# Second half of the final layer norm: PSUM pools for the shift tiles, the tile pairs finished on the PE, and the pacing of the scale steps

A Trainium2 kernel in Tile, reviewed for correctness before it was run.

## The reference

~~~python
import jax, jax.numpy as jnp
from jax import lax
import numpy as np
D_MODEL = 2048
BATCH = 1
SEQ = 512
DEPTH = 2
N_MIXERS = 2
BLOCK = 128
NEG_INF = -1e30
RMS_EPS = 1e-6
FOX_HEAD_DIM = 64
FOX_HEADS = D_MODEL // FOX_HEAD_DIM
FOX_WIDTH = FOX_HEADS * FOX_HEAD_DIM
FOX_IN = 4 * FOX_WIDTH + FOX_HEADS
SWA_HEAD_DIM = 64
SWA_Q_HEADS = D_MODEL // SWA_HEAD_DIM
SWA_KV_HEADS = SWA_Q_HEADS // 8
SWA_GROUP = SWA_Q_HEADS // SWA_KV_HEADS
SWA_WINDOW = 128
SWA_WIDTH = SWA_Q_HEADS * SWA_HEAD_DIM
SWA_KV_WIDTH = SWA_KV_HEADS * SWA_HEAD_DIM
SWA_IN = 2 * SWA_WIDTH + 2 * SWA_KV_WIDTH
ROPE_THETA = 500000.0
ROT_DIM = SWA_HEAD_DIM // 4
N_FOX_LAYERS = (DEPTH + 1) // 2
N_SWA_LAYERS = DEPTH // 2
def rmsnorm(x, g):
    x32 = x.astype(jnp.float32)
    y = x32 * lax.rsqrt(jnp.mean(x32 * x32, axis=-1, keepdims=True) + RMS_EPS)
    return (y * g.astype(jnp.float32)).astype(x.dtype)
def partial_rope(x, pos):
    half = ROT_DIM // 2
    inv_freq = ROPE_THETA ** (-jnp.arange(half, dtype=jnp.float32) / half)
    ang = pos[:, None] * inv_freq[None, :]
    cos = jnp.cos(ang)[None, :, None, :]
    sin = jnp.sin(ang)[None, :, None, :]
    x32 = x.astype(jnp.float32)
    x1, x2 = x32[..., :half], x32[..., half:ROT_DIM]
    rot = jnp.concatenate([x1 * cos - x2 * sin, x2 * cos + x1 * sin], axis=-1)
    return jnp.concatenate([rot.astype(x.dtype), x[..., ROT_DIM:]], axis=-1)
def fox_attention(q, k, v, log_f):
    B, S, H, d = q.shape
    nb = S // BLOCK
    scale = d ** -0.5
    c = jnp.cumsum(log_f, axis=1).transpose(0, 2, 1)
    kf = k.astype(jnp.float32)
    key_pos = jnp.arange(S)
    qb = q.reshape(B, nb, BLOCK, H, d).transpose(1, 0, 2, 3, 4)
    cb = c.reshape(B, H, nb, BLOCK).transpose(2, 0, 1, 3)
    def one_block(args):
        qi, ci, i = args
        s = jnp.einsum('bqhd,bkhd->bhqk', qi.astype(jnp.float32), kf) * scale
        s = s + ci[..., None] - c[:, :, None, :]
        qpos = i * BLOCK + jnp.arange(BLOCK)
        mask = key_pos[None, :] <= qpos[:, None]
        s = jnp.where(mask[None, None], s, NEG_INF)
        p = jax.nn.softmax(s, axis=-1).astype(v.dtype)
        return jnp.einsum('bhqk,bkhd->bqhd', p, v)
    out = lax.map(one_block, (qb, cb, jnp.arange(nb)))
    return out.transpose(1, 0, 2, 3, 4).reshape(B, S, H * d)
def swa_attention(q, k, v, sinks):
    B, S = q.shape[:2]
    nb = S // BLOCK
    scale = SWA_HEAD_DIM ** -0.5
    qb = q.reshape(B, nb, BLOCK, SWA_KV_HEADS, SWA_GROUP, SWA_HEAD_DIM)
    def band(t):
        tp = jnp.pad(t, ((0, 0), (BLOCK, 0), (0, 0), (0, 0)))
        tp = tp.reshape(B, nb + 1, BLOCK, SWA_KV_HEADS, SWA_HEAD_DIM)
        return jnp.concatenate([tp[:, :-1], tp[:, 1:]], axis=2)
    kw, vw = band(k), band(v)
    s = jnp.einsum('bnqhgd,bnkhd->bnhgqk', qb.astype(jnp.float32), kw.astype(jnp.float32)) * scale
    t_loc = jnp.arange(BLOCK)[:, None]
    j_loc = jnp.arange(2 * BLOCK)[None, :]
    diff = t_loc + BLOCK - j_loc
    key_abs = (jnp.arange(nb)[:, None, None] - 1) * BLOCK + j_loc[None]
    mask = (diff >= 0)[None] & (diff < SWA_WINDOW)[None] & (key_abs >= 0)
    s = jnp.where(mask[None, :, None, None], s, NEG_INF)
    sink = sinks.astype(jnp.float32).reshape(SWA_KV_HEADS, SWA_GROUP)[None, None, :, :, None, None]
    m = jnp.maximum(jnp.max(s, axis=-1, keepdims=True), sink)
    e = jnp.exp(s - m)
    denom = jnp.sum(e, axis=-1, keepdims=True) + jnp.exp(sink - m)
    p = (e / denom).astype(v.dtype)
    o = jnp.einsum('bnhgqk,bnkhd->bnqhgd', p, vw)
    return o.reshape(B, S, SWA_WIDTH)
def first_inputs(seed: int = 0) -> dict:
    key = jax.random.key(seed)
    ks = jax.random.split(key, 10)
    x = jax.random.normal(ks[0], (BATCH, SEQ, D_MODEL), jnp.float32)
    norm_g = 1.0 + 0.02 * jax.random.normal(ks[1], (DEPTH, D_MODEL), jnp.float32)
    fox_w_in = jax.random.normal(ks[2], (N_FOX_LAYERS, D_MODEL, FOX_IN), jnp.float32) * D_MODEL ** -0.5
    fox_b_f = (jnp.linspace(1.0, 6.0, FOX_HEADS, dtype=jnp.float32)[None, :]
               + 0.1 * jax.random.normal(ks[3], (N_FOX_LAYERS, FOX_HEADS), jnp.float32))
    fox_w_out = jax.random.normal(ks[4], (N_FOX_LAYERS, FOX_WIDTH, D_MODEL), jnp.float32) * FOX_WIDTH ** -0.5
    swa_w_in = jax.random.normal(ks[5], (N_SWA_LAYERS, D_MODEL, SWA_IN), jnp.float32) * D_MODEL ** -0.5
    swa_sinks = 0.5 * jax.random.normal(ks[6], (N_SWA_LAYERS, SWA_Q_HEADS), jnp.float32)
    swa_w_out = jax.random.normal(ks[7], (N_SWA_LAYERS, SWA_WIDTH, D_MODEL), jnp.float32) * SWA_WIDTH ** -0.5
    final_g = 1.0 + 0.02 * jax.random.normal(ks[8], (D_MODEL,), jnp.float32)
    return {"x": x, "norm_g": norm_g, "fox_w_in": fox_w_in, "fox_b_f": fox_b_f,
            "fox_w_out": fox_w_out, "swa_w_in": swa_w_in, "swa_sinks": swa_sinks,
            "swa_w_out": swa_w_out, "final_g": final_g}
def first_block(x, norm_g, fox_w_in, fox_b_f, fox_w_out, swa_w_in, swa_sinks, swa_w_out, final_g):
    B, S, _ = x.shape
    pos = jnp.arange(S, dtype=jnp.float32)
    for i in range(DEPTH):
        h = rmsnorm(x, norm_g[i])
        j = i // N_MIXERS
        if i % N_MIXERS == 0:
            p = h @ fox_w_in[j]
            W = FOX_WIDTH
            q = p[..., :W].reshape(B, S, FOX_HEADS, FOX_HEAD_DIM)
            k = p[..., W:2 * W].reshape(B, S, FOX_HEADS, FOX_HEAD_DIM)
            v = p[..., 2 * W:3 * W].reshape(B, S, FOX_HEADS, FOX_HEAD_DIM)
            gate = p[..., 3 * W:4 * W]
            log_f = jax.nn.log_sigmoid(p[..., 4 * W:].astype(jnp.float32) + fox_b_f[j].astype(jnp.float32))
            y = fox_attention(q, k, v, log_f)
            w_out = fox_w_out[j]
        else:
            p = h @ swa_w_in[j]
            WQ, WK = SWA_WIDTH, SWA_KV_WIDTH
            q = p[..., :WQ].reshape(B, S, SWA_Q_HEADS, SWA_HEAD_DIM)
            k = p[..., WQ:WQ + WK].reshape(B, S, SWA_KV_HEADS, SWA_HEAD_DIM)
            v = p[..., WQ + WK:WQ + 2 * WK].reshape(B, S, SWA_KV_HEADS, SWA_HEAD_DIM)
            gate = p[..., WQ + 2 * WK:]
            q = partial_rope(q, pos)
            k = partial_rope(k, pos)
            y = swa_attention(q, k, v, swa_sinks[j])
            w_out = swa_w_out[j]
        y = y * jax.nn.silu(gate)
        x = x + y @ w_out
    return rmsnorm(x, final_g)
DEPTH_2 = 1
CHUNK = 64
D_RWKV = D_MODEL // 2
D_HGRN = D_MODEL - D_RWKV
RWKV_HEAD = 64
RWKV_HEADS = D_RWKV // RWKV_HEAD
DECAY_RANK = max(32, int(round(1.8 * D_RWKV ** 0.5 / 32)) * 32)
A_RANK = max(32, int(round(1.8 * D_RWKV ** 0.5 / 32)) * 32)
VRES_RANK = max(32, int(round(1.3 * D_RWKV ** 0.5 / 32)) * 32)
HGRN_EXPAND = 128
HGRN_HEADS = D_HGRN // HGRN_EXPAND
HGRN_HEAD_V = D_HGRN // HGRN_HEADS
RWKV_COLS = 4 * D_RWKV + DECAY_RANK + A_RANK
HGRN_COLS = 4 * D_HGRN
IN_COLS = RWKV_COLS + HGRN_COLS
ALPHA = (2 * DEPTH_2) ** 0.25
BETA = (8 * DEPTH_2) ** -0.25
LN_EPS = 1e-5
GN_EPS = 64e-5
RMS_EPS_2 = 1e-5
LB_FLOOR = 1e-30
def _heads(t, n):
    return t.reshape(t.shape[:-1] + (-1, n))
def _layer_norm(x, w, b):
    x = x.astype(jnp.float32)
    mu = jnp.mean(x, -1, keepdims=True)
    var = jnp.mean(jnp.square(x - mu), -1, keepdims=True)
    return (x - mu) * lax.rsqrt(var + LN_EPS) * w + b
def _token_shift(y, mu):
    y_prev = jnp.pad(y, ((0, 0), (1, 0), (0, 0)))[:, :-1]
    return y + mu * (y_prev - y)
def _rwkv7_scan(r, w, k, v, a_vec, b_vec):
    Bsz, T, H, N = r.shape
    def step(S, inp):
        r_t, w_t, k_t, v_t, a_t, b_t = inp
        sa = jnp.einsum('bhij,bhj->bhi', S, a_t)
        S = S * w_t[:, :, None, :] + sa[..., None] * b_t[:, :, None, :] + v_t[..., None] * k_t[:, :, None, :]
        return S, jnp.einsum('bhij,bhj->bhi', S, r_t)
    S0 = jnp.zeros((Bsz, H, N, N), jnp.float32)
    xs = tuple(jnp.moveaxis(t, 1, 0) for t in (r, w, k, v, a_vec, b_vec))
    _, o = lax.scan(step, S0, xs)
    return jnp.moveaxis(o, 0, 1)
def _rwkv7_branch(rw, v_first, w0, w_up, a0, a_up, k_k, k_a, r_k, gn_w, gn_b, v_mix):
    r, k, v, z, wd, ad = jnp.split(
        rw, [D_RWKV, 2 * D_RWKV, 3 * D_RWKV, 4 * D_RWKV, 4 * D_RWKV + DECAY_RANK], axis=-1)
    w_raw = w0 + jnp.tanh(wd) @ w_up
    decay = jnp.exp(-jnp.exp(-jax.nn.softplus(-w_raw) - 0.5))
    a = jax.nn.sigmoid(a0 + ad @ a_up)
    if v_mix is None:
        v_first = v
    else:
        v0, v_down, v_up = v_mix
        v = v + (v_first - v) * jax.nn.sigmoid(v0 + (v @ v_down) @ v_up)
    kk = _heads(k * k_k, RWKV_HEAD)
    kk = kk / jnp.maximum(jnp.sqrt(jnp.sum(kk * kk, -1, keepdims=True)), 1e-12)
    k = k * (1.0 + (a - 1.0) * k_a)
    rh, kh, vh = _heads(r, RWKV_HEAD), _heads(k, RWKV_HEAD), _heads(v, RWKV_HEAD)
    ah = _heads(a, RWKV_HEAD)
    o = _rwkv7_scan(rh, _heads(decay, RWKV_HEAD), kh, vh, -kk, kk * ah)
    mu = jnp.mean(o, -1, keepdims=True)
    var = jnp.mean(jnp.square(o - mu), -1, keepdims=True)
    o = (o - mu) * lax.rsqrt(var + GN_EPS) * _heads(gn_w, RWKV_HEAD) + _heads(gn_b, RWKV_HEAD)
    o = o + jnp.sum(rh * kh * _heads(r_k, RWKV_HEAD), -1, keepdims=True) * vh
    return o.reshape(rw.shape[:-1] + (D_RWKV,)) * jax.nn.silu(z), v_first
def _hgrn2_chunkwise(q, log_f, k, i):
    Bsz, T, H, DK = q.shape
    DV = i.shape[-1]
    NC = T // CHUNK
    def to_chunks(t):
        return jnp.moveaxis(t.reshape(Bsz, NC, CHUNK, H, t.shape[-1]), 1, 0)
    causal = jnp.tril(jnp.ones((CHUNK, CHUNK), bool))[None, :, :, None, None]
    def step(S, inp):
        q_c, lf_c, k_c, i_c = inp
        b = jnp.cumsum(lf_c, axis=1)
        diff = b[:, :, None] - b[:, None, :]
        decay = jnp.where(causal, jnp.exp(jnp.where(causal, diff, 0.0)), 0.0)
        att = jnp.einsum('btshd,bshd->btsh', q_c[:, :, None] * decay, k_c)
        o_intra = jnp.einsum('btsh,bshv->bthv', att, i_c)
        o_inter = jnp.einsum('bthd,bhdv->bthv', q_c * jnp.exp(b), S)
        b_last = b[:, -1]
        k_dec = k_c * jnp.exp(b_last[:, None] - b)
        S = S * jnp.exp(b_last)[..., None] + jnp.einsum('bshd,bshv->bhdv', k_dec, i_c)
        return S, o_intra + o_inter
    S0 = jnp.zeros((Bsz, H, DK, DV), jnp.float32)
    _, o = lax.scan(step, S0, (to_chunks(q), to_chunks(log_f), to_chunks(k), to_chunks(i)))
    return jnp.moveaxis(o, 0, 1).reshape(Bsz, T, H, DV)
def _hgrn2_branch(hg, lb, g_norm_w):
    q, f_raw, i_in, z = jnp.split(hg, 4, axis=-1)
    q = jax.nn.silu(q)
    log_lb = jnp.log(jnp.maximum(lb, LB_FLOOR))
    log_f = jnp.logaddexp(log_lb, jnp.log1p(-lb) + jax.nn.log_sigmoid(f_raw))
    k = (1.0 - lb) * jax.nn.sigmoid(-f_raw)
    o = _hgrn2_chunkwise(_heads(q, HGRN_EXPAND), _heads(log_f, HGRN_EXPAND),
                         _heads(k, HGRN_EXPAND), _heads(i_in, HGRN_HEAD_V))
    o = o * lax.rsqrt(jnp.mean(o * o, -1, keepdims=True) + RMS_EPS_2)
    return o.reshape(hg.shape[:-1] + (D_HGRN,)) * g_norm_w * jax.nn.silu(z)
def second_inputs(seed: int = 0) -> dict:
    key = jax.random.key(seed)
    ks = jax.random.split(key, 24)
    L, L1 = DEPTH_2, DEPTH_2 - 1
    def nrm(k, shape, s):
        return s * jax.random.normal(k, shape, jnp.float32)
    x = nrm(ks[0], (BATCH, SEQ, D_MODEL), 1.0)
    col_scale = jnp.concatenate([
        jnp.ones((2 * D_RWKV,), jnp.float32), jnp.full((D_RWKV,), BETA, jnp.float32),
        jnp.ones((D_RWKV + DECAY_RANK + A_RANK,), jnp.float32),
        jnp.ones((2 * D_HGRN,), jnp.float32), jnp.full((D_HGRN,), BETA, jnp.float32),
        jnp.ones((D_HGRN,), jnp.float32)])
    w_in = nrm(ks[1], (L, D_MODEL, IN_COLS), D_MODEL ** -0.5) * col_scale
    shift_mu = jax.random.uniform(ks[2], (L, RWKV_COLS), jnp.float32)
    ramp = (jnp.arange(D_RWKV, dtype=jnp.float32) / (D_RWKV - 1)) ** 0.85
    w_decay0 = -6.0 + 5.0 * ramp + nrm(ks[3], (L, D_RWKV), 0.1)
    w_decay_up = nrm(ks[4], (L, DECAY_RANK, D_RWKV), 0.3 * DECAY_RANK ** -0.5)
    a0 = nrm(ks[5], (L, D_RWKV), 0.1)
    a_up = nrm(ks[6], (L, A_RANK, D_RWKV), 0.3 * A_RANK ** -0.5)
    k_k = 0.85 + nrm(ks[7], (L, D_RWKV), 0.05)
    k_a = 1.0 + nrm(ks[8], (L, D_RWKV), 0.05)
    r_k = nrm(ks[9], (L, D_RWKV), 0.1)
    ln_x_w = 1.0 + nrm(ks[10], (L, D_RWKV), 0.05)
    ln_x_b = nrm(ks[11], (L, D_RWKV), 0.02)
    v_mix0 = 1.0 + nrm(ks[12], (L1, D_RWKV), 0.1)
    v_mix_down = nrm(ks[13], (L1, D_RWKV, VRES_RANK), D_RWKV ** -0.5)
    v_mix_up = nrm(ks[14], (L1, VRES_RANK, D_RWKV), 0.3 * VRES_RANK ** -0.5)
    lb_logits = nrm(ks[15], (L, D_HGRN), 0.5)
    g_norm_w = 1.0 + nrm(ks[16], (L, D_HGRN), 0.05)
    w_out = nrm(ks[17], (L, D_MODEL, D_MODEL), BETA * D_MODEL ** -0.5)
    ln_w = 1.0 + nrm(ks[18], (L, D_MODEL), 0.05)
    ln_b = nrm(ks[19], (L, D_MODEL), 0.02)
    return {"x": x, "w_in": w_in, "shift_mu": shift_mu, "w_decay0": w_decay0,
            "w_decay_up": w_decay_up, "a0": a0, "a_up": a_up, "k_k": k_k, "k_a": k_a,
            "r_k": r_k, "ln_x_w": ln_x_w, "ln_x_b": ln_x_b, "v_mix0": v_mix0,
            "v_mix_down": v_mix_down, "v_mix_up": v_mix_up, "lb_logits": lb_logits,
            "g_norm_w": g_norm_w, "w_out": w_out, "ln_w": ln_w, "ln_b": ln_b}
def second_block(x, w_in, shift_mu, w_decay0, w_decay_up, a0, a_up, k_k, k_a, r_k, ln_x_w, ln_x_b,
              v_mix0, v_mix_down, v_mix_up, lb_logits, g_norm_w, w_out, ln_w, ln_b):
    out_dtype = x.dtype
    lb_sm = jax.nn.softmax(lb_logits.astype(jnp.float32), axis=0)
    lower_bounds = jnp.cumsum(lb_sm, axis=0) - lb_sm[0]
    h = x.astype(jnp.float32)
    v_first = None
    for l in range(DEPTH_2):
        proj = jnp.einsum('btd,dc->btc', h, w_in[l].astype(jnp.float32))
        rw = _token_shift(proj[..., :RWKV_COLS], shift_mu[l])
        hg = proj[..., RWKV_COLS:]
        v_mix = None if l == 0 else (v_mix0[l - 1], v_mix_down[l - 1], v_mix_up[l - 1])
        o_rwkv, v_first = _rwkv7_branch(rw, v_first, w_decay0[l], w_decay_up[l], a0[l], a_up[l],
                                        k_k[l], k_a[l], r_k[l], ln_x_w[l], ln_x_b[l], v_mix)
        o_hgrn = _hgrn2_branch(hg, lower_bounds[l], g_norm_w[l])
        y = jnp.einsum('btc,cd->btd', jnp.concatenate([o_rwkv, o_hgrn], axis=-1), w_out[l])
        h = _layer_norm(ALPHA * h + y, ln_w[l], ln_b[l])
    return h.astype(out_dtype)
def setup_inputs(seed=0):
    out = dict(first_inputs(seed))
    for name, value in second_inputs(seed + 1).items():
        if name != "x":
            out[name + "_2"] = value
    return out
def reference(
    x, norm_g, fox_w_in, fox_b_f, fox_w_out, swa_w_in, swa_sinks, swa_w_out, final_g, w_in_2,
    shift_mu_2, w_decay0_2, w_decay_up_2, a0_2, a_up_2, k_k_2, k_a_2, r_k_2, ln_x_w_2, ln_x_b_2,
    v_mix0_2, v_mix_down_2, v_mix_up_2, lb_logits_2, g_norm_w_2, w_out_2, ln_w_2, ln_b_2,
):
    x = first_block(
        x, norm_g, fox_w_in, fox_b_f, fox_w_out, swa_w_in, swa_sinks, swa_w_out, final_g,
    )
    return second_block(
        x, w_in_2, shift_mu_2, w_decay0_2, w_decay_up_2, a0_2, a_up_2, k_k_2, k_a_2, r_k_2,
        ln_x_w_2, ln_x_b_2, v_mix0_2, v_mix_down_2, v_mix_up_2, lb_logits_2, g_norm_w_2,
        w_out_2, ln_w_2, ln_b_2,
    )
_drawn_inputs = setup_inputs
def setup_inputs(seed=0):
    import zlib
    import numpy as np
    out = dict(_drawn_inputs(seed))
    spreads = {}
    factors = {'norm_g': 6.604,
     'swa_sinks': 34.329,
     'final_g': 2.683,
     'w_decay_up_2': 8.0,
     'a0_2': 7.577,
     'a_up_2': 2.82,
     'k_k_2': 45.332,
     'k_a_2': 6.186,
     'ln_x_w_2': 20.57,
     'ln_x_b_2': 47.664,
     'g_norm_w_2': 15.595,
     'ln_b_2': 2.809}
    for name, (base, spread) in spreads.items():
        noise = np.random.default_rng([zlib.crc32(name.encode()), seed]).standard_normal(out[name].shape)
        drawn = base * np.exp(spread * noise) if base else spread * noise
        out[name] = __import__('jax').numpy.asarray(drawn.astype(out[name].dtype))
    for name, factor in factors.items():
        out[name] = (out[name] * factor).astype(out[name].dtype)
    return out
~~~

## The kernel before

This version passed the check below.

Parts that the change does not touch are left out, as marked.

~~~python
from contextlib import ExitStack
import numpy as np
import concourse.bass as bass
from concourse import mybir
F32 = mybir.dt.float32
F32R = mybir.dt.float32r
U32 = mybir.dt.uint32
I32 = mybir.dt.int32
AF = mybir.ActivationFunctionType
ALU = mybir.AluOpType
PSUM = bass.MemoryType.PSUM
DRAM = bass.MemoryType.DRAM
D = 2048
T = 512
KT = 16
BIG = 1e30
FMAX = 3.0e38
EPS1 = 1e-6
EPS2 = 1e-5
GN_EPS = 64e-5
KAPPA = float(np.exp(-0.5))
ALPHA = 2.0 ** 0.25
PAR2 = [("mu", 33)] + [(n, 8) for n in ("w0", "a0", "kk", "ka", "rk", "lw", "lb", "lbl", "gn")] \
    + [("lnw", 16), ("lnb", 16)]
class Clock:
    HOP = 0.045
    LAT = dict(tensor=0.163, vector=0.08, scalar=0.095, gpsimd=0.045, sync=0.0)
    SWITCH = 0.16
# ... lines 29 to 170 left out
BANKS = dict(p_lora="ss", m_step="ss", lev64="s", lev_m="s", **dict.fromkeys(
    ("p_kk2", "p_bonus", "p_tok", "m_zo", "lev16", "lev16b", "lev32", "lev32b", "ch_z", "ch_u",
     "ch_u2", "ch_u3", "ch_s", "f_3", "tok", "state", "fin3"), "t"))
class Kern:
    NRAW, NW, LEAD, LEAD_RAW, BUDGET, MARGIN, POOL_LO = 3, 3, 2, 2, 1.8, 0.1, True
# ... lines 176 to 184 left out
    def tile(self, pool, shape, dt, tag, bufs=1):
        t = pool.tile(list(shape), dt, tag=tag, name=tag, bufs=bufs)
# ... lines 187 to 195 left out
    def tmp(self, tag, shape=(128, 512), dt=F32, bufs=1):
        return self.tile(self.p_t, shape, dt, tag, bufs)
    P = tmp
    def ps(self, p, shape=(128, 512)):
        pool, bufs = self.psum[p]
        return self.tile(pool, shape, F32, p, bufs)
# ... lines 202 to 213 left out
    def load_raw(self, end):
        while self.n_raw < min(end, len(self.chunks)):
            b, c = self.chunks[self.n_raw]
            t = self.tile(self.p_raw, (128, 512), F32, "raw", self.NRAW)
# ... lines 218 to 223 left out
    def split_to(self, end):
        nc = self.nc
        while self.n_split < min(end, len(self.chunks)):
            self.load_raw(self.n_split + self.LEAD_RAW)
            t = self.raw.pop(self.n_split)
            if self.chunks[self.n_split][0]["width"] < 128:
                w = self.tile(self.p_wh, (128, 512), F32, "wh", self.NW)
# ... lines 231 to 236 left out
            else:
                hi = self.tile(self.p_wh, (128, 512), F32R, "wh", self.NW)
                lo = self.tile(self.p_wl, (128, 512), F32R, "wl", self.NW)
# ... lines 240 to 250 left out
    def tr(self, out, in_):
        k = in_.partition_size()
        self.nc.tensor.transpose(out, in_, self.ident[0:k, 0:k])
    def thread(self, steps, first=False, carry=False):
        th = dict(steps=[(tuple(s) + ((), None, 1)[len(s) - 1:]) for s in steps], ready=self.clk,
                  fin=0.0, carry=carry)
# ... lines 257 to 319 left out
    def stream(self, groups):
        for blocks, defer in groups:
# ... lines 322 to 338 left out
            for i, (b, c, k, ts) in enumerate(slots):
# ... lines 340 to 345 left out
                if "ps" not in b:
                    if b["pool"] == "proj":
                        if len(self.evq) == self.psum["proj"][1]:
                            self.require(self.evq.pop(0))
                        self.evq.append(("evac", id(b)))
# ... lines 351 to 376 left out
    def evac(self, b, ts):
# ... lines 378 to 380 left out
        evs = [("evac", id(b))] * done + (ev if isinstance(ev, list) else [ev] if ev else [])
        self.thread([(f, need, evs)] + more, first=True)
    def blk(self, w, idx, evac, width=128, need=None):
        return dict(w=self.I[w], idx=idx, evac=evac, width=width, nch=KT * width // 512, need=need,
                    layer={"w_swa": 1, "w_mix": 2}.get(w, 0), pool="proj",
                    rhs=(lambda: self.y) if need else (lambda: self.h))
    def split(self, src, hi, lo):
# ... lines 388 to 403 left out
    def norm_scale(self, layer):
        nc = self.nc
        S = {}
# ... lines 407 to 412 left out
        def b():
            self.newton_rsqrt(self.rsb, S["m"], S["t"])
        self.thread([(lambda: None, [("acc", layer)], None), (a,), (b, [], ("rsb", layer))],
                    carry=True)
    def rsqrt(self, m, r):
# ... lines 418 to 441 left out
    def run(self):
        tc, nc, I = self.tc, self.nc, self.I
        with ExitStack() as es:
            def pool(name, bufs=1, **kw):
                return es.enter_context(tc.tile_pool(name=name, bufs=bufs, **kw))
# ... lines 447 to 450 left out
            self.psum = {n: (pool("ps" + n, 1, space=PSUM), b)
                         for n, b in (("proj", 3), ("s", 2), ("t", 2), ("y", 1))}
            dp = self.dp = pool("dram", 1, space=DRAM)
            e1 = ExitStack()
            py = e1.enter_context(tc.tile_pool(name="y2", bufs=1))
            self.p_t = e1.enter_context(tc.tile_pool(name="tmp", bufs=1))
            hh = [self.tile(hp, (128, 2, T), F32R, f"hh{k}") for k in range(KT // 2)]
            self.h = [[hh[k // 2][:, k % 2, :] for k in range(KT)],
                      [self.tile(hp, (128, T), F32R, f"hl{k}") for k in range(KT)]]
            y1 = [[self.tile(hp, (128, 4, T), F32R, f"y{x}{k}") for k in range(2)] for x in "hl"]
            y2 = [[self.tile(py, (128, 4, T), F32R, f"y{x}{k}") for k in range(2, 4)] for x in "hl"]
            self.y = [[t[:, i, :] for t in y1[x] + y2[x] for i in range(4)] for x in range(2)]
            self.xd = [dp.tile([128, T], F32, name=f"xd{k}") for k in range(KT)]
            self.cd = dp.tile([32, T], F32, name="cd")
            self.di, self.dw, self.dt = (dp.tile([n], F32, name=x) for x, n in (
                ("di", 8 * 16512), ("dw", 16 * 4160), ("dt", 64 * 256)))
            with tc.manual_schedule():
                def const(name, p=cp):
                    ap = I[name]
                    t = self.tile(p, ap.shape, ap.dtype, name)
# ... lines 471 to 482 left out
                self.p_t = es.enter_context(tc.tile_pool(name="mix", bufs=1))
# ... lines 484 to 486 left out
    def start(self):
# ... lines 488 to 510 left out
        self.ones = self.tile(self.cp, (128, 128), F32, "ones")
        nc.vector.memset(self.ones, 1.0)
        self.l2c = self.tile(self.cp, (128, 1), F32, "l2c")
        nc.vector.memset(self.l2c, 8.0 * float(np.log(2.0)))
        self.rsb = self.tile(self.cp, (128, T), F32, "rsb")
# ... lines 516 to 527 left out
        def loads():
# ... lines 529 to 536 left out
            self.bones = self.tile(self.cp, (128, 128), F32R, "ones_r")
# ... lines 538 to 542 left out
        self.norm_scale(0)
        self.thread([(loads, [("acc", 0)], None), (self.derived, [], "const")] + self.derived2())
    def derived(self):
        nc = self.nc
# ... lines 547 to 557 left out
        der = self.tile(self.cp, (128, 33 + 8 + 8 + 8), F32, "der")
# ... lines 559 to 566 left out
    def derived2(self):
        nc = self.nc
        S = {}
        def a():
            lbt = self.tile(self.cp, (128, 7, 8), F32, "lbt")
# ... lines 572 to 589 left out
    def out_evac(self, n, res, layer):
        g0 = 16 * layer
        S = {}
# ... lines 593 to 605 left out
        def evac(ps):
            if n == KT - 1:
                self.norm_scale(layer)
            if n < 3:
                self.thread([(load, [], ("xr", layer, n))])
            ev = [("fed", layer, n)] + ([("acc", layer)] if n == KT - 1 else [])
            return (add(ps), [("xr", layer, n)] + ([("fed", layer, n - 3)] if n >= 3 else []), None,
                    (lo, [], ev))
        def start():
            if n >= 3:
                self.thread([(load, [], ("xr", layer, n))])
        return start, evac
    def out_groups(self, w, evac, need):
# ... lines 619 to 637 left out
    def fox_f(self, ps):
        nc = self.nc
        S = {}
# ... lines 641 to 666 left out
    def fox_evac(self, st, u, which, ps):
# ... lines 668 to 670 left out
        if which == "v":
            def f():
                st[u, "vf"] = vf = self.tmp("vf")
                nc.vector.tensor_tensor(out=vf, in0=ps, in1=self.rsb, op=ALU.mult)
            self.thread(self.fox_unit(st, u))
            return f, rs + pre("fvt"), ("fv", u)
        if which == "g":
# ... lines 678 to 743 left out
    def fox_unit(self, st, u):
        nc = self.nc
        S = {}
# ... lines 747 to 845 left out
    def rope(self):
# ... lines 847 to 851 left out
        def scale():
            for t in (self.ropec, self.ropes):
                nc.vector.tensor_tensor(out=t, in0=t, in1=self.rsb, op=ALU.mult)
        self.thread([(load,), (scale, [("rsb", 1)], "rope")])
    def swa_evac(self, st, u, which, ps):
        nc = self.nc
# ... lines 858 to 889 left out
        if which == "q":
            self.thread(self.swa_unit(st, u))
        return f, rs + ["rope"] + need, None, (f2, [], ("s" + which, u))
    def swa_unit(self, st, u):
        nc = self.nc
        S = {}
# ... lines 896 to 971 left out
    def mix_setup(self):
# ... lines 973 to 982 left out
        self.mat = [self.tile(self.hp, (128, 8, 256), F32, f"yh{i}") for i in range(2)]
# ... lines 984 to 987 left out
        zero[0:1] = self.mat
        self.thread([(lambda t=t: nc.gpsimd.memset(t, 0.0), [("rsb", 2)], None) for t in zero] +
                    [(lambda: None, [], "zeroed")])
        t = [self.tile(self.hp, (128, 4, T), F32, f"yl{i}") for i in range(2)]
# ... lines 992 to 1016 left out
    def mix_evac(self, st, u, which, ps):
# ... lines 1018 to 1020 left out
        if which in "wrkvz":
# ... lines 1022 to 1028 left out
            S = {}
            def f():
# ... lines 1031 to 1033 left out
                nc.scalar.activation(t, raw[:, 1:513], AF.Copy, scale=c2["omu"][:, i:i + 1])
            def shift():
                t = S["t"]
                nc.vector.scalar_tensor_tensor(out=t, in0=raw[:, 0:512],
# ... lines 1038 to 1061 left out
            if which == "w":
                more = [(shift, [], evs), (w1,), (w2, [], "wd")]
            elif which == "z":
                more = [(shift, [], evs), (z1, [("pops", u)]), (z2, [], ("rz", u))]
            else:
                more = [(shift, [], evs + [("r" + which, u)])]
            if which == "k":
                for th in self.rwkv_unit(st, u):
                    self.thread(th)
            return (f, need, None, *more)
        if which in "if":
# ... lines 1073 to 1076 left out
            if which == "f":
                for th in self.hgrn_unit(st, u):
                    self.thread(th)
            return f, rs + need, ("h" + which, u)
        if which == "q":
# ... lines 1082 to 1084 left out
        S = {}
# ... lines 1086 to 1097 left out
    def rwkv_unit(self, st, u):
# ... lines 1099 to 1101 left out
        S = {}
# ... lines 1103 to 1346 left out
        def lev32b():
            W = S["W"]
# ... lines 1349 to 1441 left out
        def f_3():
# ... lines 1443 to 1446 left out
            nc.vector.scalar_tensor_tensor(out=y, in0=p.rearrange("p c t -> p (c t)"),
                                           scalar=c2["lw"], in1=y, op0=ALU.mult, op1=ALU.add)
            nc.vector.scalar_tensor_tensor(out=y, in0=y, scalar=c2["lb"], in1=st["z", u],
                                           op0=ALU.add, op1=ALU.mult)
# ... lines 1451 to 1471 left out
        M = seq((p_tok("v"), [("rv", u)] + pre2("chs"), "tokv", 0),
# ... lines 1473 to 1504 left out
        K = seq((p_tok("b"), [("pops", u)] + pre("chs"), None),
                (p_tok("k"), (), "tok"))
        B = seq((p_ops4, [("mar", u)], "ops"),
# ... lines 1508 to 1517 left out
    def hgrn_setup(self):
# ... lines 1519 to 1523 left out
        def four(tag):
            return take(lambda: self.tile(self.hp, (128, 4, T), F32R, tag), 4)
# ... lines 1526 to 1544 left out
        for k in range(8):
            steps += [(hi(k),), (lo(k), [], ("ym", k))]
        self.thread(steps)
    def hgrn_unit(self, st, u):
        nc = self.nc
        mm, tr, ps, P = self.mm, self.tr, self.ps, self.P
        c2 = {k: v[:, u:u + 1] for k, v in self.c2.items()}
        S = {}
# ... lines 1553 to 1651 left out
        def lev_m(m):
            def f():
                p = ps("s", (128, 4, 32))
                F = S["F"]
# ... lines 1656 to 1664 left out
                F = c4(F[:, m.bit_length() % 2, :])
# ... lines 1666 to 1715 left out
            S["x"] = P("raw", (128, 4, 128))
            for c in range(4):
                nc.scalar.activation(S["x"][:, c, :], S["o"][:, c, :], AF.Square,
                                     accum_out=n[:, 0, c:c + 1])
        def fin2():
            n, x = S["n"], S["x"]
            nc.vector.tensor_scalar(n[:, 0, :], n[:, 0, :], 1.0 / 128, EPS2, ALU.mult, ALU.add)
            self.small_rsqrt(n[:, 1, :], n[:, 0, :], n[:, 2, :])
            nc.vector.tensor_tensor(out=x, in0=S["o"],
                                    in1=n[:, 1, :].unsqueeze(2).to_broadcast([128, 4, 128]),
                                    op=ALU.mult)
        def fin3():
            p = ps("t", (128, 4, 128))
            for c in range(4):
                tr(p[:, c, :], S["x"][:, c, :])
            y = st["ho", u]
            nc.vector.scalar_tensor_tensor(out=y, in0=p.rearrange("p c t -> p (c t)"),
                                           scalar=c2["gn"], in1=y, op0=ALU.mult, op1=ALU.mult)
            nc.scalar.activation(self.y[0][8 + u], y, AF.Copy)
        def fin4():
            nc.vector.tensor_tensor(out=self.y[1][8 + u], in0=st["ho", u],
                                    in1=self.y[0][8 + u].bitcast(F32), op=ALU.subtract)
        def seq(*items):
            r = []
            for f, need, ev, *back in items:
                evs = [e if isinstance(e, tuple) else (e, u) for e in
                       (ev if isinstance(ev, list) else [ev] if ev else [])]
                r.append((f, list(need), evs, back[0] if back else 1))
            return r
        pre = lambda *n: [(x, u - 1) for x in n] if u else []
        E = seq((prep0, [("pops", 7)], None)) if u == 0 else []
        E += seq((prep1, [("hf", u)] + (pre("hlev") or [("msp", 7), ("ops", 7)]), None),
                 (prep2, (), None),
                 (prep3, (), None),
                 (prep4, (), None))
        if u == 0:
            E += seq((self.hgrn_masks, (), None, 0))
            self.thread([(self.hgrn_setup, [("rfin", 7)], None)])
        E += seq((prep5, [("hq", u)] + (pre("hout", "hst") or [("mzo", 7), ("chs", 6)]), "hqk0"),
                 (lev64, (), None),
                 (qk_dec, (), "hqk", 0),
                 (lev_1, pre("hlm") or [("ch", 6, 3)], None),
                 (lev_1b, (), None, 0),
                 (lev_e(2), (), None, 2),
                 (lev_m(1), (), None, 1))
        ms = (2, 4, 8, 16, 32)
        for i, m in enumerate(ms):
            if i < 4:
                E += seq((lev_e(ms[i + 1]), (), None, 0))
            E += seq((lev_f(m), (), "hlev" if m == 32 else None),
                     (lev_m(m), (), "hlm" if m == 32 else None, 0 if m < 32 else 1))
        E += seq((outp((0, 1)), [("hst", u)] + (pre("hf2") or [("rf1", 7)]), None, 0),
                 (outp((2, 3)), (), "hout"),
                 (fin1, pre("hfin"), None),
                 (fin2, (), "hf2"),
                 (fin3, [("ho", u), ("ym", 7)], None),
                 (fin4, (), ["hfin", ("ym", 8 + u)]))
        K = seq((tok("ti"), [("hi", u)] + (pre("hout") or [("chs", 7)]), "hti"),
                (tok("tk"), [("hqk", u)], None),
                (state, (), "hst"))
        return E, K
    def fin_evac(self, n):
        nc = self.nc
        S = {}
        def load():
            S["x"] = self.P(("er", "ek", "ev")[n % 3])
            nc.sync.dma_start(S["x"], self.xd[n])
        def scale():
            if n == 0:
                self.ga = self.P("fga", (128, 16))
                nc.vector.tensor_scalar_mul(self.ga, self.par[:, 32:48], ALPHA)
                self.tt, self.t2 = [], []
            xr = S["x"]
            nc.vector.scalar_tensor_tensor(out=xr, in0=xr, scalar=self.ga[:, n:n + 1],
                                           in1=self.rsb, op0=ALU.mult, op1=ALU.mult)
        def pivot():
            nc.gpsimd.tensor_tensor(out=S["x"], in0=S["x"], in1=self.piv, op=ALU.subtract)
        def add(ps):
            def f():
                t = self.last_x(n)
                nc.vector.tensor_tensor(out=t, in0=ps, in1=S["x"], op=ALU.add)
                if n < 4:
                    if n == 0:
                        self.pacc = self.P("pm")
                        nc.gpsimd.tensor_copy(self.pacc, t)
                    else:
                        nc.gpsimd.tensor_tensor(out=self.pacc, in0=self.pacc, in1=t, op=ALU.add)
                else:
                    self.ln_sq(n)
                if n == 8:
                    nc.scalar.log_exp()
                    self.ln_rows()
            return f
        def mean4():
            p = self.ps("t")
            self.mm(p, self.ones, self.pacc, True, True)
            self.piv = self.P("pt")
            nc.vector.tensor_scalar_mul(self.piv, p, 1.0 / 512)
        def sub4(i):
            def f():
                t = self.tt[i]
                nc.vector.tensor_tensor(out=t, in0=t, in1=self.piv, op=ALU.subtract)
                self.ln_sq(i)
            return f
        def start():
            if n >= 3:
                self.thread([(load,), (scale,), (pivot, ["piv"], ("fx", n))] if n > 3 else
                            [(load,), (scale, [], ("fx", n))])
        def evac(ps):
            if n < 3:
                self.thread([(load, [("hfin", 7)]), (scale, [], ("fx", n))])
            if n < 4:
                more = []
                if n == 3:
                    more = [(mean4, [], "piv")]
                    for i in range(4):
                        more += [(sub4(i),), (lambda i=i: self.ln_acc(i), [], ("facc", i)),
                                 (lambda i=i: self.ln_w(i), [], ("lw", i))]
            else:
                more = [(lambda: self.ln_acc(n), [("facc", n - 1)], ("facc", n)),
                        (lambda: self.ln_w(n), [], ("lw", n))]
            return (add(ps), [("fx", n)] + ([("facc", n - 2)] if n > 3 else []), None, *more)
        def evac_half(ps, ts):
            i = ts.start * 2 // T
            if i == 0:
                self.last_x(n)
                self.sq[n] = self.P("esz", bufs=2)
            t, sq = self.tt[n][:, ts], self.sq[n][:, ts]
            if n == KT - 2 and i == 0:
                self.p1, self.p2 = self.ps("t"), self.ps("t")
                self.ln = [self.P(x) for x in ("kt", "raw", "sgt", "ez")]
            p1, p2 = self.p1[:, ts], self.p2[:, ts]
            def add():
                nc.vector.tensor_tensor(out=t, in0=ps[:, ts], in1=S["x"][:, ts], op=ALU.add)
                if n == KT - 2:
                    nc.scalar.activation(sq, t, AF.Square)
                else:
                    nc.vector.tensor_tensor(out=sq, in0=t, in1=t, op=ALU.mult)
            def acc():
                a1, a2 = self.a1[:, ts], self.a2[:, ts]
                nc.gpsimd.tensor_tensor(out=a1, in0=a1, in1=t, op=ALU.add)
                nc.vector.tensor_tensor(out=a2, in0=a2, in1=sq, op=ALU.add)
            def sums():
                self.mm(p1, self.ones, self.a1[:, ts], True, False)
                self.mm(p2, self.ones, self.a2[:, ts], True, False)
            def sums2():
                self.mm(p1, self.ones, t, False, True)
                self.mm(p2, self.ones, sq, False, True)
            if n == KT - 2:
                return (add, [("fx", n), ("facc", n - 1)], None, (acc,), (sums, [], ("sums", i)))
            return (add, [("fx", n)], None, (sums2, [("sums", i)], None), *self.last_norm(i, ts))
        return start, evac_half if n >= KT - 2 else evac
    def last_x(self, n):
        if n % 2 == 0:
            self.t2.append(self.tile(self.hp, (128, 2, T), F32, f"hh{n // 2}"))
        self.tt.append(self.t2[n // 2][:, n % 2, :])
        return self.tt[n]
    def ln_sq(self, n):
        self.sq[n] = self.P("pr") if n == 0 else self.P("esz", bufs=2)
        self.nc.scalar.activation(self.sq[n], self.tt[n], AF.Square)
    def ln_acc(self, n):
        nc = self.nc
        t, sq = self.tt[n], self.sq[n]
        if n == 0:
            self.a1, self.a2 = self.P("pq"), sq
            nc.gpsimd.tensor_copy(self.a1, t)
        else:
            nc.gpsimd.tensor_tensor(out=self.a1, in0=self.a1, in1=t, op=ALU.add)
            nc.vector.scalar_tensor_tensor(out=self.a2, in0=self.a2, scalar=D * EPS2 / 128 if n == 1
                                           else 0.0, in1=sq, op0=ALU.add, op1=ALU.add)
    def ln_w(self, n):
        x = self.tt[n][:, T // 2:]
        self.nc.scalar.activation(x, x, AF.Copy, scale=self.c2["lnw"][:, n:n + 1])
    def ln_rows(self):
        nc = self.nc
        t = [self.tile(self.hp, (128, T), F32, f"hl{10 + k}") for k in range(5)]
        for k in range(4):
            nc.sync.dma_start(t[k][0:2, :], self.I["lnrow"][:, T * k:T * k + T])
        self.wb = [t[n // 4][0:2, 128 * (n % 4):128 * (n % 4) + 128] for n in range(KT)]
        self.mr = t[4][0:2, 0:T // 2]
        nc.vector.memset(self.mr, 1.0)
    def plan_extra(self):
        def pair(i):
            return lambda: [self.tile(self.hp, (128, T), F32R, f"hl{2 * i + j}") for j in range(2)]
        n = len(self.chunks)
        for i in range(5):
            self.extra[n - 5 + i] = pair(i)
    def last_norm(self, i, ts):
        nc = self.nc
        mean, v, r, q = [x[:, ts] for x in self.ln]
        p1, p2 = self.p1[:, ts], self.p2[:, ts]
        c2 = self.c2
        wide = lambda t: t.unsqueeze(1).to_broadcast([128, 2, T // 2])
        def s1():
            nc.scalar.activation(q, p1, AF.Square, scale=1.0 / D)
            nc.vector.tensor_scalar_mul(mean, p1, 1.0 / D)
            nc.vector.scalar_tensor_tensor(out=v, in0=p2, scalar=1.0 / D, in1=q, op0=ALU.mult,
                                           op1=ALU.subtract)
            if i:
                for n in range(KT // 2):
                    self.thread([(scale(n), [("rln", i)] + [("lw", m) for m in (2 * n, 2 * n + 1) if m < 14],
                                  ("lx", i, n), 2)])
                return
            steps = [(sub(n), [], None, 2) for n in range(4)]
            for n in range(KT // 2):
                steps.append((scale(n), [("rln", i)], ("lx", i, n), 2))
                steps += [(sub(m), [], None, 0) for m in range(n + 4, min(n + 5, KT // 2))]
            self.thread(steps)
        def s2():
            self.rsqrt(v, r)
        def s3():
            self.newton_rsqrt(r, v, q)
            if i:
                nc.vector.scalar_tensor_tensor(out=self.mr[0:1, :], in0=mean[0:1, :], scalar=-1.0,
                                               in1=r[0:1, :], op0=ALU.mult, op1=ALU.mult)
        def sub(n):
            def f():
                x = self.t2[n][:, :, ts]
                nc.vector.tensor_tensor(out=x, in0=x, in1=wide(mean), op=ALU.subtract)
            return f
        def scale(n):
            def f():
                x = self.t2[n][:, :, ts]
                if i and n == KT // 2 - 1:
                    for m in range(2):
                        nc.vector.scalar_tensor_tensor(
                            out=x[:, m], in0=x[:, m], scalar=c2["lnw"][:, 2 * n + m:2 * n + m + 1],
                            in1=r, op0=ALU.mult, op1=ALU.mult)
                else:
                    nc.vector.tensor_tensor(out=x, in0=x, in1=wide(r), op=ALU.mult)
                if i:
                    self.thread([(shift(n), [("lx", i, n), "mr"] + [("lz", n - 3)] * (n > 2), None),
                                 (last(n), [], ("lz", n)), (out(n),)])
                else:
                    self.thread([(affine(n), [("lx", i, n)], None), (out(n),)])
            return f
        S = {}
        def shift(n):
            def f():
                S[n] = p = self.ps("sy"[n % 3 == 2], (128, 2, T // 2))
                for m in range(2):
                    self.mm(p[:, m], self.wb[2 * n + m], self.mr, True, n not in BY_PE,
                            skip_group_check=True)
                if n in BY_PE:
                    for m in range(2):
                        self.mm(p[:, m], self.ident, self.t2[n][:, m, ts], False, True,
                                skip_group_check=True)
            return f
        def last(n):
            def f():
                x = self.t2[n][:, :, ts]
                if n in BY_PE:
                    nc.scalar.activation(x, S[n], AF.Copy)
                else:
                    nc.vector.tensor_tensor(out=x, in0=S[n], in1=x, op=ALU.add)
            return f
        def affine(n):
            def f():
                for m in (2 * n, 2 * n + 1):
                    x = self.tt[m][:, ts]
                    w, b = (c2[k][:, m:m + 1] for k in ("lnw", "lnb"))
                    if m in LN_DVE:
                        nc.vector.tensor_scalar(x, x, w, b, ALU.mult, ALU.add)
                    else:
                        nc.scalar.activation(x, x, AF.Identity, scale=w, bias=b)
            return f
        def out(n):
            return lambda: nc.sync.dma_start(
                self.out[2 * n:2 * n + 2].rearrange("n p t -> p n t")[:, :, ts],
                self.t2[n][:, :, ts])
        BY_PE, LN_DVE = (1, 4), (4, 15)
        return [(s1, [], None, 0), (s2,), (s3, [], [("rln", i)] + ["mr"] * i)]
def blocks_of(w, order=None, width=128):
    n = w.shape[1] // width
    w = w.reshape(KT, 128, n, width).transpose(2, 1, 0, 3)
    if order is not None:
        w = w[order]
    return np.ascontiguousarray(w)
def cols(v):
    return np.asarray(v).reshape(-1, 128).T
SWA_HEADS = [h for u in range(16) for h in ((u, 8 + u) if u < 8 else (8 + u, 16 + u))]
def arrays_of(inp):
    g = lambda n: np.asarray(inp[n])
    A = {}
    A["x"] = np.ascontiguousarray(g("x")[0].T.reshape(KT, 128, T))
    w = g("fox_w_in")[0]
    order = [o * 16 + u for o in (2, 3, 1, 0) for u in range(16)]
    A["w_fox"] = blocks_of(w[:, 0:8192], order)
    A["w_foxf"] = blocks_of(w[:, 8192:8224], width=32)
    A["w_foxo"] = blocks_of(g("fox_w_out")[0])
    A["fox_bf"] = np.ascontiguousarray(g("fox_b_f").reshape(32, 1))
    hp = np.concatenate([np.arange(64) + 64 * h for h in SWA_HEADS])
    w = g("swa_w_in")[0]
    wq, wk, wv, wg = w[:, :2048], w[:, 2048:2304], w[:, 2304:2560], w[:, 2560:]
    A["w_swa"] = np.concatenate([blocks_of(wk), blocks_of(wv), blocks_of(wq[:, hp]),
                                 blocks_of(wg[:, hp])])
    A["w_swao"] = blocks_of(g("swa_w_out")[0][hp])
    A["sinks"] = np.ascontiguousarray(g("swa_sinks")[0][SWA_HEADS])
    A["par"] = np.ascontiguousarray(np.concatenate(
        [cols(g("norm_g")[0]), cols(g("norm_g")[1]), cols(g("final_g"))], axis=1))
    w = g("w_in_2")[0]
    A["w_mix"] = blocks_of(w)
    A["w_mixo"] = blocks_of(g("w_out_2")[0])
    up = np.stack([g(n)[0].reshape(64, 8, 128) for n in ("w_decay_up_2", "a_up_2")], 2)
    A["w_up"] = np.ascontiguousarray(np.concatenate([up, up]).transpose(1, 0, 2, 3))
    src = {"mu": "shift_mu", "w0": "w_decay0", "a0": "a0", "kk": "k_k", "ka": "k_a", "rk": "r_k",
           "lw": "ln_x_w", "lb": "ln_x_b", "lbl": "lb_logits", "gn": "g_norm_w", "lnw": "ln_w",
           "lnb": "ln_b"}
    A["par2"] = np.ascontiguousarray(np.concatenate(
        [cols(g(src[n] + "_2")[0]) for n, _ in PAR2], axis=1))
    A["lnrow"] = np.ascontiguousarray(np.stack([g("ln_w_2")[0], g("ln_b_2")[0]]))
    i = np.arange(128)
    A["ident"] = np.eye(128, dtype=np.float32)
    A["fmask"] = np.where(i[None, :] > i[:, None], BIG, 0).astype(np.float32)
    j = np.arange(256)
    d = i[:, None] + 128 - j[None, :]
    A["smask"] = np.where((d >= 0) & (d < 128), 0, BIG).astype(np.float32)
    inv = (500000.0 ** (-np.arange(8, dtype=np.float32) / 8)).astype(np.float32)
    ang = np.arange(T, dtype=np.float32)[None, :] * inv[:, None]
    c = np.ones((64, T), np.float32)
    s = np.zeros((64, T), np.float32)
    c[0:8] = c[8:16] = np.cos(ang)
    s[0:8] = -np.sin(ang)
    s[8:16] = np.sin(ang)
    A["ropec"] = np.concatenate([c, c])
    A["ropes"] = np.concatenate([s, s])
    h = i // 64
    bo = (h[:, None] == h[None, :]).astype(np.float32)
    A["bones"] = bo
    A["rm"] = np.stack([(i // 16) % 2 == n for n in (0, 1)], 1).astype(np.float32)
    up = np.concatenate([i[:, None] < i[None, :], i[:, None] <= i[None, :]], axis=1)
    A["mmask"] = up.astype(np.uint32)
    sm = np.ones((128, 129), np.float32)
    sm[:, 0] = 0
    A["scanmask"] = sm
    A["id16"] = np.ascontiguousarray(np.tile(np.eye(16, dtype=np.float32).reshape(1, 256), (64, 1)))
    j = i[0:32]
    hm = [(j[:, None] // 2 == j[None, :] // 2) & (j[:, None] <= j[None, :])]
    for m in (2, 4, 8, 16):
        b = j // m
        hm.append(b[:, None] + 1 == b[b % 2 == 1][None, :])
    A["hmask"] = np.tile(np.concatenate(hm, axis=1).astype(np.uint32), (4, 1))
    hs = np.ones((128, T), np.float32)
    hs[:, ::64] = 0
    A["hscan"] = hs
    return A
def kernel(**inputs):
    import concourse.bacc as bacc
    import concourse.tile as tile
    from concourse.bass_utils import run_bass_kernel_spmd
    nc = bacc.Bacc("TRN2", target_bir_lowering=False, num_devices=1)
    arrays, aps = {}, {}
    for name, a in arrays_of(inputs).items():
        arrays[f"in_{name}_dram"] = a
        aps[name] = nc.dram_tensor(f"in_{name}_dram", a.shape, mybir.dt.from_np(a.dtype),
                                   kind="ExternalInput").ap()
    out = nc.dram_tensor("out_0_dram", (KT, 128, T), F32, kind="ExternalOutput").ap()
    with tile.TileContext(nc) as tc:
        Kern(tc, aps, out).run()
    r = run_bass_kernel_spmd(nc, [arrays], core_ids=[0])
    got = r.results[0]["out_0_dram"]
    return np.ascontiguousarray(got.reshape(D, T).T).reshape(1, T, D)
~~~

## The change

The tail of the kernel normalises the last 256 tokens in eight tile pairs, each scaled, shifted by a two-row matmul and stored. The change gives pairs 1, 3 and 5 to the PE and ScalarE path, so three of the eight final adds leave VectorE. Their shift tiles go into the three `proj` banks, idle once the last projection is evacuated; the remaining pairs use `s` and `y`. The pacing condition on pair n-3 moves from the shift matmul to the scale before it, so that VectorE finishes old pairs before it scales new ones.

~~~diff
--- before.py
+++ after.py
@@ -1912,10 +1912,10 @@
             nc.vector.scalar_tensor_tensor(out=v, in0=p2, scalar=1.0 / D, in1=q, op0=ALU.mult,
                                            op1=ALU.subtract)
             if i:
                 for n in range(KT // 2):
-                    self.thread([(scale(n), [("rln", i)] + [("lw", m) for m in (2 * n, 2 * n + 1) if m < 14],
-                                  ("lx", i, n), 2)])
+                    self.thread([(scale(n), [("rln", i)] + [("lw", m) for m in (2 * n, 2 * n + 1) if m < 14]
+                                  + [("lz", n - 3)] * (n > 2), ("lx", i, n), 2)])
                 return
             steps = [(sub(n), [], None, 2) for n in range(4)]
             for n in range(KT // 2):
                 steps.append((scale(n), [("rln", i)], ("lx", i, n), 2))
@@ -1943,17 +1943,17 @@
                             in1=r, op0=ALU.mult, op1=ALU.mult)
                 else:
                     nc.vector.tensor_tensor(out=x, in0=x, in1=wide(r), op=ALU.mult)
                 if i:
-                    self.thread([(shift(n), [("lx", i, n), "mr"] + [("lz", n - 3)] * (n > 2), None),
+                    self.thread([(shift(n), [("lx", i, n), "mr"], None),
                                  (last(n), [], ("lz", n)), (out(n),)])
                 else:
                     self.thread([(affine(n), [("lx", i, n)], None), (out(n),)])
             return f
         S = {}
         def shift(n):
             def f():
-                S[n] = p = self.ps("sy"[n % 3 == 2], (128, 2, T // 2))
+                S[n] = p = self.ps("proj" if n in BY_PE else "y" if n in (2, 7) else "s", (128, 2, T // 2))
                 for m in range(2):
                     self.mm(p[:, m], self.wb[2 * n + m], self.mr, True, n not in BY_PE,
                             skip_group_check=True)
                 if n in BY_PE:
@@ -1982,9 +1982,9 @@
         def out(n):
             return lambda: nc.sync.dma_start(
                 self.out[2 * n:2 * n + 2].rearrange("n p t -> p n t")[:, :, ts],
                 self.t2[n][:, :, ts])
-        BY_PE, LN_DVE = (1, 4), (4, 15)
+        BY_PE, LN_DVE = (1, 3, 5), (4, 15)
         return [(s1, [], None, 0), (s2,), (s3, [], [("rln", i)] + ["mr"] * i)]
 def blocks_of(w, order=None, width=128):
     n = w.shape[1] // width
     w = w.reshape(KT, 128, n, width).transpose(2, 1, 0, 3)
~~~

## The check

The check is the build for the chip, then a run in the instruction-level simulator with its race detector on. The run must end, and the outputs must be finite and agree with the reference within bounds. The ways it can end:

A. it passes
B. a data race: two accesses to the same memory (SBUF, PSUM or DRAM) that nothing orders, a PSUM bank conflict among them
C. a semaphore race: a wait that different increments can meet, or an increment or clear that is not ordered with a wait and can change what the wait sees
D. deadlock or hang: instructions wait on each other for ever, whether the build finds the cycle, the simulator stops, or the run times out
E. NaN or inf turns up in an output or on the way
F. wrong values: finite, but they differ from the reference by more than the check allows
G. a read of memory that was never written or still holds another tile's data, or an access out of bounds
H. the build refuses the kernel: no space, an operand or instruction that the hardware rules do not allow, or a check of the builder such as low-precision accumulation
I. the chip stops the program with an error

## The review, before the run

The change touches only the `i == 1` path of `last_norm`: where each shift tile lives, which pairs finish on PE plus ScalarE, and where the `("lz", n - 3)` condition sits.

**Pacing.** `shift(n)` no longer names `lz`. Its thread is created inside `scale(n)`'s body and needs `("lx", i, n)`, which `scale(n)` raises. `scale(n)` now needs `("lz", n - 3)` for n > 2, so `shift(n)` still comes after `last(n-3)`. The dependency chains are 0→3→6, 1→4→7 and 2→5. Pairs 0, 1 and 2 wait only on `rln`, `lw` and `mr`, and every `lz` is raised by a `last` that waits on nothing later. There is no event cycle.

**`proj`, three slots, tiles 1, 3, 5.** There are three tiles for three banks, so they never wait on one another. Earlier holders are projection blocks. When half 1's `s1` is emitted, block 15's second `add` has run. `sums2` waited on `("sums", 1)`, which follows block 14's `add`, itself behind `("facc", 13)`. Every reader of an older `proj` tile therefore precedes `shift(1)`, and no later block competes.

**`s`, two slots, tiles 0, 4, 6.** Tile 6 needs `lz 3`, and `scale(3)` needed `lz 0`, so tile 0 is free by then. If 6 came before 4, tile 4 would take tile 0's slot. Both orders work.

**`y`, one slot, tiles 2 and 7.** This is the place that deserves the least trust. `shift(7)` is tied to `lz 4` and `lz 1`, not to `lz 2`. If it were emitted before `last(2)`, it would ask for a bank whose reader comes later.

For that, `scale(4)`, `last(4)` and `scale(7)`, all VectorE work, would have to overtake `last(2)`, also on VectorE. `last(2)` is ready once `shift(2)`'s two small matmuls end. `scale(4)` cannot start until `last(1)`, a ScalarE copy that follows four matmuls. The natural order puts `last(2)` several steps ahead, although no event states it.

**Written bits.** For PE pairs, both halves of one bank are opened with start set, then both accumulate `self.ident` times x. The Trainium skill's PSUM page says a starting matmul clears the bits of the whole 2 KiB bank. On that reading half 0's second matmul replaces the shift instead of adding to it.

The missing term would be `lnb` (about 0.056) plus a small residual mean. The construction and its `skip_group_check=True` are unchanged and passed for pairs 1 and 4. Changing the pool does not change the sequence within a bank. Going from two pairs to three would matter only if such an error had been hiding just under the bound. The hi/lo splits and Newton steps elsewhere suggest a tight bound, which two wrong half-pairs would already have broken.

**Values.** Pairs 3 and 5 cover features m = 6, 7, 10 and 11. All are below 14, so `ln_w` has scaled them and `scale` waits for `("lw", m)`. Pair 4 moves to the VectorE add, whose shift matmuls are closed by `n not in BY_PE`. Pair 7 keeps its special scale with `lnw`. `last` branches on the same `BY_PE` as `shift`, so no pair gets x twice or not at all.

**Memory and operands.** `S[n]` is keyed by n. ScalarE overwrites x only after reading the PSUM that PE produced from x, and the store follows `last`; these are tile dependencies. The tile is 2 × 256 fp32, exactly one bank, and the pool name is a valid key of `self.psum`. `last` reads one PSUM operand. The first half does not use these tiles, and `LN_DVE` is unchanged.

**Races and semaphores.** No manual semaphore is added, and the tile framework orders each bank's reuse.

Chances: A 83%, B 1%, C 1%, D 7%, E 1%, F 4%, G 1%, H 2%, I 0%.

Forecast: A.

## The result

The version gave wrong values.

~~~text
output 0 (1, 512, 2048): relative error 2.212e-02 (under 2e-2 is asked for); farthest at (0, 363, 894): -0.20939767360687256 for 0.10969869047403336
~~~

## The repair

A later version passed the same check. Against the failing version:

~~~diff
--- before.py
+++ after.py
@@ -1948,23 +1948,23 @@
                                  (last(n), [], ("lz", n)), (out(n),)])
                 else:
                     self.thread([(affine(n), [("lx", i, n)], None), (out(n),)])
             return f
         S = {}
         def shift(n):
             def f():
                 S[n] = p = self.ps("proj" if n in BY_PE else "y" if n in (2, 7) else "s", (128, 2, T // 2))
                 for m in range(2):
-                    self.mm(p[:, m], self.wb[2 * n + m], self.mr, True, n not in BY_PE,
+                    self.mm(p[:, m], self.wb[2 * n + m], self.mr, m == 0, m == 1 and n not in BY_PE,
                             skip_group_check=True)
                 if n in BY_PE:
                     for m in range(2):
-                        self.mm(p[:, m], self.ident, self.t2[n][:, m, ts], False, True,
+                        self.mm(p[:, m], self.ident, self.t2[n][:, m, ts], False, m == 1,
                                 skip_group_check=True)
             return f
         def last(n):
             def f():
                 x = self.t2[n][:, :, ts]
                 if n in BY_PE:
                     nc.scalar.activation(x, S[n], AF.Copy)
                 else:
                     nc.vector.tensor_tensor(out=x, in0=S[n], in1=x, op=ALU.add)
~~~

## Which parts matter

Each of these was run through the same check:

- only the part of the repair at lines 1957 to 1957 (from `self.mm(p[:, m], self.wb[2 * n + m], self.mr, True, n not in BY_PE,`) of the failing version: passed the check
- only the part of the repair at lines 1961 to 1961 (from `self.mm(p[:, m], self.ident, self.t2[n][:, m, ts], False, True,`) of the failing version: gave wrong values, as before

## Why

The fault is in `shift(n)`, for the pairs in `BY_PE`. The tile `p` is 2 × 256 fp32 values, which is 2 KiB per partition, one PSUM bank. Both halves `p[:, 0]` and `p[:, 1]` therefore share a bank. Reading the fourth and fifth arguments of `self.mm` as start and stop (its body is left out), PE runs four matmuls in this order:

1. `self.mm(p[:, m], self.wb[2 * n + m], self.mr, True, n not in BY_PE,` with m = 0 writes the shift into half 0 and sets its written bits.
2. The same line with m = 1 starts again. It clears the bits of the whole bank, leaves the data, writes the shift into half 1 and sets the bits of half 1 only.
3. `self.mm(p[:, m], self.ident, self.t2[n][:, m, ts], False, True,` with m = 0 finds the bits of half 0 clear. It overwrites, so the half holds x and the shift is lost.
4. The same line with m = 1 finds the bits set and adds, so half 1 is right.

The Trainium skill's page "PSUM — Partial Sum Buffer" states this rule: a second starting matmul in the same bank and quadrants makes the first group's next matmul overwrite its partial sum, with no error. The `last` step then copies the tile out, and feature tile m = 2n lacks `lnw * (-mean * r) + lnb` for tokens 256 to 511.

The message fits. Feature 894 is 6 × 128 + 126, which is tile 6, the first half of pair 3. Token 363 lies in the second half of the tokens. Pair 3 is one of those the change put on the PE path.

The wrong share of the output is one of 32 parts per PE pair: 2/32 before (tiles 2 and 8), 3/32 after (tiles 2, 6 and 10). Suppose the error is a ratio of norms, the output has an RMS near 1, and each part is equally wrong. Then 2.212e-2 / sqrt(3/32) gives a missing term of about 0.072 RMS. That is close to the 0.056 spread of `lnb` combined with a residual mean. Two pairs would give 0.072 × sqrt(2/32), about 1.8e-2, just under 2e-2. So the earlier version very likely carried the same fault and passed under the bound. Its error value is not shown.

The repair that counts is the start flag at line 1957, `m == 0`. Now one matmul clears the bank. The m = 1 shift finds clear bits, overwrites and sets them, and both identity matmuls then add. The run with line 1957 alone passed. This cures the arithmetic; `skip_group_check=True` stands in both versions.

Line 1961 changes only the stop flag, and alone it gave wrong values as before. For pairs off the PE path, line 1957 also alters the stop flag. That is not tested apart from the start flag, but the PSUM page says stop has no observable effect.

Pairs off the PE path were right all along. Each half gets one matmul, and clearing bits does not touch data. The new pools and the moved `lz` condition stay in the passing version, so they are not the cause.

The evidence does not settle the exact error formula, the error of each tile, or whether two pairs under the new pacing would pass (not run).

## On a chip

Yes: by the rule below the chip would lose the same term, with no error raised; this was not run. The Trainium skill's PSUM page gives, as measured on trn2, that a starting matmul clears the written bits of the whole 2 KiB bank in the quadrants it writes, and that the other group's next matmul then overwrites its partial sum.

## The review in hindsight

The review found the mechanism and then talked itself out of it. It said that "half 0's second matmul replaces the shift instead of adding to it", which is the fault. The step that went wrong is "The hi/lo splits and Newton steps elsewhere suggest a tight bound, which two wrong half-pairs would already have broken." The bound was guessed from the style of other code, and the earlier pass was taken as proof that the values were right.

A sum with the review's own numbers would have cast doubt on that. Each PE pair leaves 1/32 of the output wrong, by about 0.056 from `lnb` alone. That is a relative error near 0.014 for two pairs and 0.017 for three, before the residual mean is added. Errors of that size can pass a loose check, and the change raises them by a factor of sqrt(3/2).

"Changing the pool does not change the sequence within a bank" was true, but it only shows that the fault was inherited. The diff line `BY_PE, LN_DVE = (1, 3, 5), (4, 15)` leaves three pairs on the faulty path where there were two. With the bit rule worked out and no line contradicting it, F deserved far more than 4%.

## What to carry to other kernels

When two accumulation groups share one PSUM bank and its quadrants and are open together, a start flag on the second clears the written bits of the first, whose next matmul then overwrites its partial sum; look for a loop over halves that starts each half before either is finished. A pass on the earlier version shows only that the error was under the bound. When a change sends more data down a path that looks wrong on paper, work out the share of the output affected and the size of the missing term, and scale both.
